# A change to a kernel

A Trainium2 kernel in Tile. Each change is traced through the code before it is run; then its result is given, and at the end why.

## The inputs

From the reference program:

~~~python
D_MODEL = 1024
BATCH = 1
SEQ = 512
DEPTH = 2
CHUNK = 64
N_A_LAYERS = DEPTH // 2
N_B_LAYERS = DEPTH - N_A_LAYERS
A_HEADS = 8
A_DQK = D_MODEL // 16
A_DV = D_MODEL // 8
A_QK = A_HEADS * A_DQK
A_V = A_HEADS * A_DV
A_IN = 2 * A_QK + 2 * A_V + 2 * A_HEADS
B_HEADS = 16
B_DH = D_MODEL // B_HEADS
B_DIM = B_HEADS * B_DH
LEFT_CHUNKS = 8
BAND = (LEFT_CHUNKS + 1) * CHUNK
MAX_REL = 256
N_REL = 2 * MAX_REL + 1
D_FF = -(-8 * D_MODEL // (3 * 256)) * 256
EPS = 1e-6
NEG_INIT = -1e30
DEPTH_2 = 1
HEAD_DIM = 64
DA_HEADS = 4
DA_QK = DA_HEADS * 2 * HEAD_DIM
DA_V = DA_HEADS * 2 * HEAD_DIM
NA_HEADS = 8
NA_W = NA_HEADS * HEAD_DIM
GRID_W = 64
NA_ROWS = 8
NA_COLS = 16
Q_BLOCK = 128
D_FF_2 = int(math.ceil(8 * D_MODEL / 3 / 256) * 256)
IN_COLS = 2 * DA_QK + DA_V + 3 * NA_W + 2 * D_MODEL
NEG = -1e30
_drawn_inputs = setup_inputs
def setup_inputs(seed=0):
    out = dict(first_inputs(seed))
    for name, value in second_inputs(seed + 1).items():
        if name != "x":
            out[name + "_2"] = value
    return out
def setup_inputs(seed=0):
    import zlib
    import numpy as np
    out = dict(_drawn_inputs(seed))
    spreads = {}
    factors = {'b_rel_bias': 3.807,
     'kv_norm_g': 3.245,
     'lambda_q1_2': 8.0,
     'subln_w_2': 3.631,
     'rpb_2': 4.007,
     'post_mix_w_2': 3.373,
     'pre_ffn_w_2': 3.435,
     'post_ffn_w_2': 4.84}
    for name, (base, spread) in spreads.items():
        noise = np.random.default_rng([zlib.crc32(name.encode()), seed]).standard_normal(out[name].shape)
        drawn = base * np.exp(spread * noise) if base else spread * noise
        out[name] = __import__('jax').numpy.asarray(drawn.astype(out[name].dtype))
    for name, factor in factors.items():
        out[name] = (out[name] * factor).astype(out[name].dtype)
    return out
~~~

## The kernel

This version passes the check below. Parts that the changes do not touch are left out, as marked.

~~~python
import numpy as np
from contextlib import ExitStack
import concourse.bass as bass
import concourse.tile as tile
from concourse import mybir
F32 = mybir.dt.float32
F32R = mybir.dt.float32r
I32 = mybir.dt.int32
AF = mybir.ActivationFunctionType
ALU = mybir.AluOpType
AX = mybir.AxisListType
T = 512
DM = 1024
KC = 8
FC = 22
EPS = 1e-6
NEGBIG = -1e30
NAF, NA2, NA3, NAH = 3, 2, 4, 6
# ... lines 19 to 30 stand in the diff
V_BG2 = 88
V_SUB = 104
V_BIF = 105
NV = 106
class Stream:
    def __init__(self, b, dram, raw_pool, hl_pool, load_ahead, split_ahead):
# ... lines 37 to 39 left out
        self.keys = []
        self.raw, self.hl = {}, {}
        self.n_load = self.n_split = 0
        self.place = {}
        self.hold = N_TILES
    def _load(self, upto):
        while self.n_load <= min(upto, N_TILES - 1):
# ... lines 47 to 51 left out
    def _split(self, upto):
        while self.n_split <= min(upto, self.hold, N_TILES - 1):
# ... lines 54 to 56 left out
            if n in self.place:
                hi, lo = self.place.pop(n)
            else:
                hi = self.hl_pool.tile([128, T], F32R, tag="whi", name=f"whi{n}")
                lo = self.hl_pool.tile([128, T], F32R, tag="wlo", name=f"wlo{n}")
# ... lines 62 to 73 left out
    def take(self, keys):
# ... lines 75 to 82 left out
        hi, lo = self.hl[n]
# ... lines 84 to 89 left out
    def add(self, label, gen, stage=0):
        self.q.append((label, gen, stage))
# ... lines 92 to 113 left out
class Builder:
    def __init__(self, tc, a):
        self.tc, self.nc, self.a = tc, tc.nc, a
    def mm(self, ps, l, r, start, stop):
        self.nc.tensor.matmul(ps, l, r, start=start, stop=stop)
# ... lines 119 to 125 left out
    def tmp(self, name):
        return self.tmp_pool.tile([128, T], F32, tag="tmp", name=self.nm(name))
# ... lines 128 to 153 left out
    def square_add(self, acc, src, first, scale=None, view=None):
# ... lines 155 to 216 left out
    def gain_square(self, m, ps, out, gain, cols=slice(0, T)):
# ... lines 218 to 227 left out
        for k, (wh, wl) in enumerate(blocks):
# ... lines 229 to 232 left out
        self.r4 = self.rstd_of(self.mean_sq([self.ss], ps), "rs")
# ... lines 234 to 236 left out
    def norm2_gen(self, ps):
# ... lines 238 to 241 left out
        self.r4 = self.small([128, 4], "r12")
        self.nc.vector.tensor_tensor(out=self.r4, in0=r1, in1=r2, op=ALU.mult)
        self.diag(self.r4, self.rb)
        self.diag(r1, self.ss2)
        yield
        self.bcast(self.rb, ps)
    def prep(self, hc, g, xh, xl):
        self.nc.scalar.activation(xh, hc, AF.Copy, scale=g)
        self.nc.vector.scalar_tensor_tensor(out=xl, in0=hc, scalar=g, in1=xh.bitcast(F32),
                                            op0=ALU.mult, op1=ALU.subtract)
    def vec(self, base, m):
        return self.vecs[:, base + m:base + m + 1]
    def unit_gen(self, keys, X, evac, ps=None):
        ps = ps if ps is not None else self.acc()
        n = len(keys)
        for k in range(n):
            wh, wl = self.st.take([keys[k]])
            self.mm3(ps, wh, wl, X[k][0], X[k][1], k == 0, k == n - 1)
            if k < n - 1:
                yield 1
        evac(ps)
        yield 1
# ... lines 264 to 266 left out
    def unit_mm(self, keys, X, ps):
        n = len(keys)
        for k in range(n):
# ... lines 270 to 286 stand in the diff
            evac(b, pss[b // 2][:, (b % 2) * 256:(b % 2) * 256 + 256])
        yield 2
    def group_gen(self, ms, keyf, X, evac, banks, n=KC):
        for k in range(n):
            for j, m in enumerate(ms):
                wh, wl = self.st.take([keyf(k, m)])
                self.mm3(banks[j], wh, wl, X[k][0], X[k][1], k == 0, k == n - 1)
            if k < n - 1:
                yield len(ms)
        for j, m in enumerate(ms):
            evac(m, banks[j])
        yield len(ms)
    def wkeys(self, name, m, n=KC):
        return [(name, k, m) for k in range(n)]
    def X(self, t=None):
        h, l = t if t is not None else (self.xh, self.xl)
        return [(h[:, k], l[:, k]) for k in range(h.shape[1])]
    @urgent(HP2)
    def scaled(self, ps, scale):
        t = self.tmp("ev")
        if scale is None:
# ... lines 308 to 325 left out
    def k_evac(self, k, scale=None):
        def f(ps):
            t = self.scaled(ps, scale)
            kh, kl = k
            for j, r, o in self.HALVES:
                self.nc.scalar.copy(kh[r, j], t[r])
# ... lines 332 to 335 left out
    def scores_qk(self, ps, q, k, j, qs, ks):
        r = self.HALVES[j][1]
        self.mm(ps, q[:, j, qs], k[0][:, j, ks], True, False)
        self.mm(ps, q[r, j, qs], k[1][r, ks], False, True)
    def scores_kq(self, ps, q, k, j, qs, ks):
        r = self.HALVES[j][1]
        self.mm(ps, k[0][:, j, ks], q[:, j, qs], True, False)
        self.mm(ps, k[1][r, ks], q[r, j, qs], False, True)
    def run(self):
        tc, nc, a = self.tc, self.nc, self.a
        self.uid = 0
        with ExitStack() as es:
            pool = lambda **k: es.enter_context(tc.tile_pool(**k))
            cp = self.cp = pool(name="const", bufs=1)
            self.tmp_pool = pool(name="tmp", bufs=4)
            self.sm_pool = pool(name="small", bufs=2)
            raw_pool = pool(name="raw", bufs=4)
            hl_pool = pool(name="hl", bufs=4)
            self.st = Stream(self, a["w"], raw_pool, hl_pool, 3, 2)
            self.h = cp.tile([128, KC, T], F32, name="h")
# ... lines 356 to 362 stand in the diff
            self.rb = cp.tile([128, T], F32, name="rb")
            self.ss = cp.tile([128, T], F32, name="ss")
            self.ss2 = cp.tile([128, T], F32, name="ss2")
            nc.gpsimd.dma_start(out=self.vecs, in_=a["vecs"])
            self.st._load(0)
            nc.sync.dma_start(out=self.h[:, 0], in_=a["x"][0])
            for c in range(1, KC):
# ... lines 370 to 376 stand in the diff
                if c < 3:
# ... lines 378 to 384 stand in the diff
            self.ffn("1", self.block2_evac())
            self.block2()
    def hot_init(self):
        z = self.tmp("hotz")
        nc = self.nc
        nc.gpsimd.memset(z, 0.0)
        nc.gpsimd.memset(z[:, 7:8], 1.0)
# ... lines 392 to 398 stand in the diff
        self.nc.scalar.copy(t[0:n], src)
        self.nc.vector.tensor_tensor(out=t[32:32 + n], in0=src, in1=t[0:n].bitcast(F32), op=ALU.subtract)
    def row_bcast(self, ps, t, r):
        self.mm(ps, self.pick[:, r:r + 1].to_broadcast([40, 128]), t, True, True)
    def onehot(self, r):
        return self.hot[:, 7 - r:7 - r + 128]
    def mlstm(self):
        tc, nc = self.tc, self.nc
        with ExitStack() as es:
# ... lines 408 to 412 left out
            pool2 = lambda **k: es2.enter_context(tc.tile_pool(reuse_waits="tile", **k))
            qkp = pool2(name="ml_qk", bufs=2)
            vp = pool2(name="ml_v", bufs=2)
# ... lines 416 to 420 left out
            hs = op.tile([128, KC, T], F32, name="hs")
            qk, vv = {}, {}
            fill = Fill()
            def q_unit(c):
                qk["q", c] = self.q_tile(qkp)
                yield from self.unit_gen(self.wkeys("a_w_in", c), X, self.q_evac(qk["q", c]))
            def k_unit(c):
                qk["k", c] = self.k_tiles(qkp)
                yield from self.unit_gen(self.wkeys("a_w_in", c + 4), X, self.k_evac(qk["k", c], 0.125))
            def v_unit(c):
# ... lines 431 to 433 left out
                def ev(b, ps):
# ... lines 435 to 439 left out
            def o_unit(h):
                def ev(ps):
# ... lines 442 to 444 left out
            def gates():
# ... lines 446 to 472 left out
                for d in range(1, 4):
                    for i in range(4 - d):
                        s = slice(i * 128, i * 128 + 128)
                        if d == 1:
                            bt = tot(i)
                        else:
                            bt = gp.tile([8, 1], F32, tag=f"gbt{d}{i}", name=f"gbt{d}{i}")
                            nc.vector.tensor_tensor(out=bt, in0=g["bt", d - 1, i], in1=tot(i + d - 1), op=ALU.add)
# ... lines 481 to 487 left out
            def gates2():
                tp = self.bank(psc, "sc")
                for b in range(4):
                    s = slice(b * 128, b * 128 + 128)
                    nc.tensor.transpose(tp[:, s], g["qv"][:, s], self.ident)
                qb = gp.tile([128, 4, 128], F32, name="gqb")
                nc.scalar.copy(qb.rearrange("p b c -> p (b c)"), tp)
                tp2 = self.bank(psc, "sc")
                for b in range(4):
                    nc.tensor.transpose(tp2[:, b * 8:b * 8 + 8], g["m"][:, b * 128:b * 128 + 128],
                                        self.ident[0:8, 0:8])
# ... lines 499 to 501 left out
            gate_ps, q_ps = self.bank(psc, "sc"), self.bank(psc, "sc")
# ... lines 503 to 510 left out
            qk["q", 0], qk["k", 0] = self.q_tile(qkp), self.k_tiles(qkp)
            k_ps = self.bank(psc, "sc")
            for _ in self.unit_mm(self.wkeys("a_w_in", 4), X, k_ps):
                pass
# ... lines 515 to 521 stand in the diff
            fill.pull(GA)
            self.q_evac(qk["q", 0])(q_ps)
            next(gg)
            fill.pull(GB)
            self.k_evac(qk["k", 0], 0.125)(k_ps)
            next(gg, None)
            for c in range(1, 4):
                fill.add(f"q{c}", q_unit(c), c - 1)
                fill.add(f"k{c}", k_unit(c), c - 1)
# ... lines 531 to 540 left out
            def S(h):
                q, k = qk["q", h // 2], qk["k", h // 2]
                bc = self.bank(psc, "sc")
# ... lines 544 to 546 left out
                for part in range(3):
                    sc = self.bank(psc, "sc")
# ... lines 549 to 604 left out
            def finalize(gr):
# ... lines 606 to 608 left out
                tp = self.bank(psc, "sc")
# ... lines 610 to 665 left out
            hh, hl = hp.tile([128, KC, T], F32R, name="hh"), hp.tile([128, KC, T], F32R, name="hl")
            XH = self.X((hh, hl))
            banks = [self.acc(), self.acc(), self.bank(psc, "sc"), self.bank(psc, "sc")]
            evac = self.res_evac(V_FFN0)
# ... lines 670 to 706 left out
    def ffn(self, w, evac, at=(2, 4), nb_pool=None, last=None):
        tc, nc = self.tc, self.nc
        with ExitStack() as es:
            pool = lambda **k: es.enter_context(tc.tile_pool(reuse_waits="tile", **k))
            ap = pool(name="ff_a" + w, bufs=1)
            pp = pool(name="ff_p" + w, bufs=8 if nb_pool is None else 6, space=bass.MemoryType.PSUM)
# ... lines 713 to 716 left out
            def ev(f, up, cols=slice(0, T)):
# ... lines 718 to 763 left out
            if at[1] > 8:
                for f, up in units[4:6]:
                    extra_banks.append(self.bank(pp, "pp"))
# ... lines 767 to 770 left out
            if last is not None:
                for f in range(2):
                    for up in (0, 1):
                        for half in range(2):
                            ev(f, up, self.HALF[half])(banks[2 * half + f][:, self.HALF[up]])
                banks = []
            for (f, up), ps in zip(units[4 - len(banks):], banks + extra_banks):
                ev(f, up)(ps)
            for f, up in units[4 + len(extra_banks):]:
                self.unit(self.wkeys(name(up), f), X, ev(f, up), ps=self.bank(pp, "pp"))
            XA = self.X((ah, al))
            if last is not None:
                self.st.pin(N_TILES - 6, [(self.xh[:, c], self.xl[:, c]) for c in range(6)])
            for m in range(KC if last is None else KC - 1):
                self.unit(self.wkeys("ffn_w_down" + w, m, FC), XA, lambda ps: evac(m, ps),
                          ps=self.bank(pp, "pp"))
            if last is not None:
                last(self.take_all(self.wkeys("ffn_w_down" + w, KC - 1, FC)), XA, pp)
    def pv_pair(self, ps, rows_out, dst, ps_name):
        nc = self.nc
        other = slice(64, 128) if rows_out.start == 0 else slice(0, 64)
# ... lines 792 to 814 stand in the diff
        nc.scalar.activation(p, p, AF.Exp, scale=-1.0, bias=mn[:, b:b + 1], accum_out=sm[:, b:b + 1])
    def softmax_scale(self, b, sm, krange, off, P):
# ... lines 817 to 836 stand in the diff
    def relpos(self):
        tc, nc, a = self.tc, self.nc, self.a
        with ExitStack() as es:
# ... lines 840 to 842 left out
            qp = pool(name="rp_q", bufs=2)
            kp = pool(name="rp_k", bufs=2)
            vp = pool(name="rp_v", bufs=2)
            pp = pool(name="rp_p", bufs=2)
            tp = pool(name="rp_t", bufs=1)
            bp = pool(name="rp_b", bufs=2)
            self.acc_pool = pool(name="rp_acc", bufs=3, space=bass.MemoryType.PSUM)
            psc = ptr = ppv = pool(name="rp_ps", bufs=5, space=bass.MemoryType.PSUM)
            kh = xp.tile([128, KC, T], F32R, name="xkh")
            kl = xp.tile([128, KC, T], F32R, name="xkl")
            y = yp.tile([128, KC, T], F32, name="rpy")
            XQ, XK = self.X(), self.X((kh, kl))
            qs, ks, vs = {}, {}, {}
            def q_unit(c):
                qs[c] = self.q_tile(qp)
                yield from self.unit_gen(self.wkeys("b_w_q", c), XQ, self.q_evac(qs[c], 0.125))
            def k_unit(c):
                ks[c] = self.k_tiles(kp)
                yield from self.unit_gen(self.wkeys("w_kv", c), XK, self.k_evac(ks[c]))
            def v_unit(j):
                yield from self.v64_unit("w_kv", 8 + 2 * j, XK, vp, vs, j)
            q_ps, k_ps = self.bank(psc, "sc"), self.bank(psc, "sc")
            norm = self.norm_gen(self.bank(ptr, "sc"))
            next(norm)
            for k, _ in enumerate(self.unit_mm(self.wkeys("b_w_q", 0), XQ, q_ps)):
                self.prep(self.h[:, k], self.vec(V_KV, k), kh[:, k], kl[:, k])
            next(norm)
            for k, _ in enumerate(self.unit_mm(self.wkeys("w_kv", 0), XK, k_ps)):
                pass
            next(norm, None)
            qs[0], ks[0] = self.q_tile(qp), self.k_tiles(kp)
            self.q_evac(qs[0], 0.125)(q_ps)
            self.k_evac(ks[0])(k_ps)
            fill = Fill()
            fill.add("v0", v_unit(0))
            fill.drain()
            for c in range(1, 8):
                fill.add(f"q{c}", q_unit(c), c - 1)
# ... lines 881 to 887 stand in the diff
            ptl = tp.tile([128, 1920], F32R, name="rp_ptl")
            def load_bias(h):
                t = bp.tile([128, T], F32, tag="rt", name=f"rt{h}")
                nc.sync.dma_start(out=t, in_=a["rt"][h])
                return t
            bias = {0: load_bias(0)}
            evac = self.res_evac(V_FFN1)
            XY = self.X((kh, kl))
            def tail_gen():
                banks = [self.acc() for _ in range(3)]
                for k in range(KC):
                    for m in range(3):
                        wh, wl = self.st.take([("b_w_o", k, m)])
                        self.mm3(banks[m], wh, wl, XY[k][0], XY[k][1], k == 0, k == KC - 1)
                        yield
                for m in range(3):
                    evac(m, banks[m])
# ... lines 905 to 917 left out
            for h in range(17):
                if h < 16:
# ... lines 920 to 924 left out
                    P[h] = pp.tile([128, 1280], F32, tag="p", name=f"rpp{h}")
                    mn, sm[h] = self.small([128, 4], "smn"), self.small([128, 4], "ssm")
                    bt = bias.pop(h)
                if h == 14:
                    fill.drain()
                    for i in range(6):
                        y_split(i)
# ... lines 932 to 938 stand in the diff
                        pull((RPF[c % 2] if h < 14 else RPT)[b])
                        if b >= RL:
                            self.softmax_scale(b - RL, sm[h], krange, off, P[h])
                if h < 16:
                    for b in range(4 - RL, 4):
                        self.softmax_scale(b, sm[h], krange, off, P[h])
# ... lines 945 to 947 left out
                if g >= 0:
                    c, rows = g // 2, slice(64 * (g % 2), 64 * (g % 2) + 64)
                    pv = self.bank(ppv, "sc")
                    v = vs[c // 2]
                    for i in range(4):
                        vi = v[:, i, g % 4].rearrange("p two d -> p (two d)")
                        r = slice(384 * i + 128 * i, 384 * i + T)
                        self.mm(pv[:, 128 * i:T], vi, pth[:, r], i == 0, False)
                        self.mm(pv[:, 128 * i:T], vi, ptl[:, r], False, i == 3)
                    self.pv_pair(pv, rows, y[rows, c], "rpy")
# ... lines 958 to 962 left out
            for m in range(3, 8):
                self.unit(self.wkeys("b_w_o", m), XY, lambda ps: evac(m, ps), ps=self.bank(psc, "sc"))
# ... lines 965 to 982 left out
    def block2(self):
        tc, nc, a = self.tc, self.nc, self.a
        with ExitStack() as es:
            x2p = es.enter_context(tc.tile_pool(name="b2_x", bufs=1, reuse_waits="tile"))
            x2 = x2p.tile([128, KC, T], F32, name="x2")
# ... lines 988 to 992 left out
            self.nb_pool = nes.enter_context(tc.tile_pool(name="b2_n", bufs=2, reuse_waits="tile",
# ... lines 994 to 1006 left out
            def last(blocks, X, pp):
                nbs = [self.bank(self.nb_pool, "nb") for _ in range(2)]
                norm = [self.norm_now([self.ss, self.ss2], nbs[i], i) for i in range(2)]
                for half in range(2):
                    ps = self.bank(pp, "pp")[:, self.HALF[0]]
                    for k, _ in enumerate(self.half_mm(blocks, X, ps, half)):
# ... lines 1013 to 1016 left out
                    self.gain_square(KC - 1, ps, z[:, KC - 1], V_PO2, self.HALF[half])
# ... lines 1018 to 1023 left out
    def mixers(self, x2):
        tc, nc, a = self.tc, self.nc, self.a
        with ExitStack() as es:
            pool = lambda **k: es.enter_context(tc.tile_pool(reuse_waits="tile", **k))
# ... lines 1028 to 1033 stand in the diff
            def q_unit(key, m):
                qs[key] = self.q_tile(qp)
                yield from self.unit_gen(self.wkeys(W, m), X, self.q_evac(qs[key], 0.125))
            def k_unit(key, m):
                ks[key] = self.k_tiles(qp)
                yield from self.unit_gen(self.wkeys(W, m), X, self.k_evac(ks[key]))
            def v128_unit(j):
                v = vp.tile([128, 4, T], F32R, tag="v", name=self.nm("v128"))
                vs["a", j] = v
                def ev(b, ps):
                    r = self.r4[:, b:b + 1]
# ... lines 1045 to 1047 left out
                                                   op0=ALU.mult, op1=ALU.subtract)
                yield from self.vquarter_gen(W, 8 + 2 * j, X, ev)
            def gate_unit(j, m):
                def ev(ps):
# ... lines 1052 to 1065 stand in the diff
            pb = pool(name="df_pb", bufs=1, space=bass.MemoryType.PSUM)
# ... lines 1067 to 1075 stand in the diff
            nc.scalar.activation(le, le, AF.Exp)
            lam = tp.tile([128, 1], F32, name="lam")
            nc.vector.tensor_scalar(out=lam, in0=le[:, 0:1], scalar1=le[:, 1:2], scalar2=0.8 - 0.6,
                                    op0=ALU.subtract, op1=ALU.add)
            sub = tp.tile([128, 1], F32, name="sub")
            nc.vector.tensor_scalar(out=sub, in0=self.vecs[:, V_SUB:V_SUB + 1], scalar1=1.0 - (0.8 - 0.6),
                                    scalar2=None, op0=ALU.mult)
            q_ps, k_ps = self.bank(psc, "sc"), self.bank(psc, "sc")
            norm = self.norm2_gen(self.bank(ptr, "sc"))
            next(norm)
            for k, _ in enumerate(self.unit_mm(self.wkeys(W, 0), X, q_ps)):
                pass
            next(norm)
            for k, _ in enumerate(self.unit_mm(self.wkeys(W, 4), X, k_ps)):
                if k == 4:
                    next(norm)
            v0 = v128_unit(0)
# ... lines 1093 to 1095 left out
            qs["a", 0], ks["a", 0] = self.q_tile(qp), self.k_tiles(qp)
            self.q_evac(qs["a", 0], 0.125)(q_ps)
            self.k_evac(ks["a", 0])(k_ps)
            for _ in v0:
                pass
            self.bcast(self.ss2, self.bank(ptr, "sc"))
            for m in range(KC):
                nc.vector.scalar_tensor_tensor(
# ... lines 1104 to 1109 stand in the diff
                fill.add(f"ak{c}", k_unit(("a", c), 4 + c), c - 1)
                if c == 1:
                    fill.add("av1", v128_unit(1))
                else:
                    gate(c - 2)
            for c in range(4):
# ... lines 1116 to 1122 stand in the diff
            ptl = tp.tile([128, 4, T], F32R, name="df_ptl")
            o = self.h
            st = {}
            def load_bias(n):
                t = bp.tile([128, T], F32, tag="bias", name=f"dfb{n}")
                nc.sync.dma_start(out=t, in_=a["dist"][n // 4, n % 4])
                return t
            bias = {0: load_bias(0)}
            def S(n):
# ... lines 1132 to 1138 left out
                bt = bias.pop(n)
                mn, sm = self.small([128, 2], "dmn"), self.small([128, 2], "dsm")
                p = [p0p.tile([128, T], F32, tag="p", name=f"dfp0_{n}"),
                     p1p.tile([128, T], F32, tag="p", name=f"dfp1_{n}")]
                q, k = qs["a", h], ks["a", h]
                bs = slice(128 * b, 128 * b + 128)
                scs = []
                for j in range(2):
                    sc = self.bank(psc, "sc")
                    self.scores_qk(sc, q, k, j, bs, slice(0, T))
                    scs.append(sc)
# ... lines 1150 to 1167 left out
            def Tr(n):
                h, b = divmod(n, 4)
                p = st.pop(n)[0][0]
                tr = self.bank(ptr, "sc")
# ... lines 1172 to 1178 left out
            def PV(h):
                v = vs["a", h // 2]
                cs = 128 * (h % 2)
                pv = self.bank(psc, "sc")
# ... lines 1183 to 1212 left out
            rows = tp.tile([4, T], F32, name="dfrows")
            nc.scalar.copy(rows, st["row"][0:4])
            fill.pull(4)
            t4 = self.bank(ptr, "sc")
            for b in range(4):
                nc.tensor.transpose(t4[:, b * 4:b * 4 + 4], rows[:, b * 128:b * 128 + 128], self.ident[0:4, 0:4])
# ... lines 1219 to 1223 left out
            tb = self.bank(ptr, "sc")
            for b in range(4):
                nc.tensor.transpose(tb[0:4, b * 128:b * 128 + 128], r[:, b], self.ident)
            self.rows_split(cc, tb[0:4])
            fill.pull(4)
            for h in range(4):
                bc = self.bank(ptr, "sc")
                self.row_bcast(bc, cc, h)
                nc.vector.scalar_tensor_tensor(out=o[:, h], in0=bc, scalar=sub, in1=o[:, h],
                                               op0=ALU.mult, op1=ALU.mult)
    def neigh(self, fill, qs, ks, vs):
        tc, nc, a = self.tc, self.nc, self.a
        with ExitStack() as es:
            pool = lambda **k: es.enter_context(tc.tile_pool(reuse_waits="tile", **k))
            pp = pool(name="na_p", bufs=2)
            tp = pool(name="na_t", bufs=1)
# ... lines 1240 to 1253 stand in the diff
            for h in range(9):
                if h < 8:
                    c = h // 2
                    fill.stage = 4 + c
                    for l in (f"bq{c}", f"bk{c}", f"bv{c // 2}"):
# ... lines 1259 to 1272 stand in the diff
                    fill.pull(NAF if h < NAH else NA2)
                    if h < 8 and b >= RL:
                        self.softmax_scale(b - RL, sm[h], krange, off, P[h])
                if h < 8:
                    for b in range(4 - RL, 4):
                        self.softmax_scale(b, sm[h], krange, off, P[h])
                fill.pull(4 if h < 8 else NA3)
                if g >= 0:
# ... lines 1281 to 1292 stand in the diff
        tc, nc = self.tc, self.nc
        with ExitStack() as es:
            pool = lambda **k: es.enter_context(tc.tile_pool(reuse_waits="tile", **k))
            yp = pool(name="br_y", bufs=1)
            gp = pool(name="br_g", bufs=3)
            pp = pool(name="br_p", bufs=6, space=bass.MemoryType.PSUM)
            yh, yl = yp.tile([128, KC, T], F32R, name="yh"), yp.tile([128, KC, T], F32R, name="yl")
            mh, ml = yp.tile([128, KC, T], F32R, name="mh"), yp.tile([128, KC, T], F32R, name="ml")
# ... lines 1301 to 1305 left out
            def gates(m):
                out = []
                for j in range(2):
                    ps = self.bank(pp, "pp")
                    for _ in self.unit_mm(self.wkeys("w_in_2", 24 + m + 8 * j), X, ps):
                        pass
                    t = self.tmp("gt")
# ... lines 1313 to 1370 left out
def _arrays(i, keys):
    f = np.float32
    A = {}
    A["x"] = np.ascontiguousarray(i["x"][0].T).reshape(KC, 128, T)
    W = {"a_w_in": i["a_w_in"][0], "a_w_out": i["a_w_out"][0], "b_w_q": i["b_w_q"][0], "w_kv": i["w_kv"],
         "b_w_o": i["b_w_o"][0], "w_in_2": i["w_in_2"][0], "w_branch_a_2": i["w_branch_a_2"][0],
         "w_branch_b_2": i["w_branch_b_2"][0], "w_out_2": i["w_out_2"][0]}
    for n, (g, u, d) in {"0": ("ffn_w_gate", "ffn_w_up", "ffn_w_down"),
# ... lines 1379 to 1381 left out
        W["ffn_w_gate" + n], W["ffn_w_up" + n], W["ffn_w_down" + n] = i[g][l], i[u][l], i[d][l]
    gate = np.zeros((DM, 128), f)
    gate[:, 0:8] = i["a_w_in"][0][:, 3072:3080]
    gate[:, 32:40] = i["a_w_in"][0][:, 3080:3088]
    W["a_w_gate"] = gate
    w = np.zeros((N_TILES, 128, T), f)
    for n, (name, k, m) in enumerate(keys):
        t, o = divmod(n, 4)
        w[t, :, o * 128:o * 128 + 128] = W[name][k * 128:k * 128 + 128, m * 128:m * 128 + 128]
    A["w"] = w
    v = np.zeros((128, NV), f)
# ... lines 1393 to 1396 left out
                    (V_SUB, i["subln_w_2"][0])):
        c = _chunks(g)
        v[:, base:base + c.shape[1]] = c
# ... lines 1400 to 1406 stand in the diff
    rt = np.asarray(i["b_rel_bias"][0])[:, np.clip(p - (x - 384), -256, 256) + 256]
    rt = np.where((p < 64) & (x >= 448), f(NEGBIG), rt)
    A["rt"] = np.ascontiguousarray(rt, f)
    pos = np.arange(T).reshape(8, 64).T.reshape(-1)
    dist = np.abs(pos[:, None] - pos[None, :]).astype(f).reshape(4, 128, T)
    slopes = np.array([2.0 ** (-2.0 * (h + 1)) for h in range(4)], f)
# ... lines 1413 to 1419 stand in the diff
        ok = (kc >= cs) & (kc < cs + 16)
        b = rpb[:, kr - r + 7, np.clip(kc - c + 15, 0, 30)]
# ... lines 1422 to 1429 stand in the diff
    i = {n: np.asarray(v) for n, v in inputs.items()}
    nc = bacc.Bacc("TRN2", target_bir_lowering=False, num_devices=1)
    a = {n: nc.dram_tensor(f"in_{n}", s, F32, kind="ExternalInput").ap() for n, s in _SHAPES.items()}
    a["out"] = nc.dram_tensor("out_t", (KC, 128, T), F32, kind="ExternalOutput").ap()
# ... lines 1434 to 1436 left out
    assert len(b.st.keys) == N_BLOCKS
    arrays = {f"in_{n}": v for n, v in _arrays(i, b.st.keys).items()}
    r = run_bass_kernel_spmd(nc, [arrays], core_ids=[0])
    o = np.asarray(r.results[0]["out_t"]).reshape(DM, 64, 8)
    return np.ascontiguousarray(o.transpose(2, 1, 0).reshape(1, T, DM))
~~~

## The check

Each version is built for the chip and then run in the instruction-level simulator with its race detector on. The run must end, and the outputs must be finite and agree with the reference within bounds. A version can fail by a data race, a semaphore race, a deadlock, NaN or inf, wrong values, a read of memory that it has not written, or a refusal by the build. The simulator fills memory that was never written with NaN and refuses most reads of bytes that still belong to an earlier tile. Tile gives a tile its slot at its first write; tiles of one tag take their slots in the order in which the code first writes them, while other ready work may be reordered; a deadlock over slots is found when the kernel is built. The race detector takes semaphore waits and drains, with what follows from them, as order. Queue order serves between TensorE's matmuls and transposes, except in the row-tile case below; on another engine it does not order a compute instruction's write after an earlier compute instruction's read, whatever the distance. It also counts as data races, when nothing orders them, two engines on one PSUM bank and 32-partition quadrant, reads included; two matmuls from different row tiles of one tiling mode into one bank and quadrant; and two Pool instructions in which different Q7 cores both read or both write the same 16 partitions, the cores being counted from each operand's start partition. A wait on an engine's compute instruction covers its earlier compute instructions. Most reads of SBUF or PSUM bytes last written under another tensor's name are refused, padding included.

## Change 1, to the kernel above

~~~diff
--- before.py
+++ after.py
@@ -19,12 +19,13 @@
 NAG = 8
 GF = 1
 NGB = 6
+P0, P1 = 4, 2
 RPF = ((2, 2, 2, 2, 6), (1, 1, 1, 1, 5))
 RPT, RPE = (1, 1, 1, 1, 3), 6
 GA, GB = 4, 4
 NL, HA, HB, HC, HD, HE, HF = 3, 3, 13, 2, 6, 4, 11
 RL = 1
-ML1, ML2 = 3, 8
+ML1, ML2 = 2, 10
 N_BLOCKS = 2552
 N_TILES = N_BLOCKS // 4
 V_MIX0, V_MIX1, V_KV, V_FFN0, V_FFN1, V_FIN, V_PRE2, V_PM2, V_PF2, V_PO2, V_GH = (8 * i for i in range(11))
@@ -270,17 +271,17 @@
             wh, wl = self.st.take([keys[k]])
             self.mm3(ps, wh, wl, X[k][0], X[k][1], k == 0, k == n - 1)
             yield 1
-    def vquarter_gen(self, name, m0, X, evac):
+    def vquarter_gen(self, name, m0, X, evac, tokens=None):
+        tokens = tokens or (lambda k, b: [x[:, b * 128:b * 128 + 128] for x in X[k]])
         pss = [self.acc(), self.acc()]
         for k in range(KC):
             wh, wl = self.st.take([(name, k, m0), (name, k, m0 + 1)])
-            xh, xl = X[k]
             for b in range(4):
                 o = pss[b // 2][:, (b % 2) * 256:(b % 2) * 256 + 256]
-                s = slice(b * 128, b * 128 + 128)
-                self.mm(o, xh[:, s], wh, k == 0 and b % 2 == 0, False)
-                self.mm(o, xh[:, s], wl, False, False)
-                self.mm(o, xl[:, s], wh, False, k == KC - 1 and b % 2 == 1)
+                xh, xl = tokens(k, b)
+                self.mm(o, xh, wh, k == 0 and b % 2 == 0, False)
+                self.mm(o, xh, wl, False, False)
+                self.mm(o, xl, wh, False, k == KC - 1 and b % 2 == 1)
             if k < KC - 1:
                 yield 2
         for b in range(4):
@@ -356,7 +357,8 @@
             self.xh = cp.tile([128, KC, T], F32R, name="xh")
             self.xl = cp.tile([128, KC, T], F32R, name="xl")
             self.vecs = cp.tile([128, NV], F32, name="vecs")
-            self.ident = cp.tile([128, 128], F32, name="ident")
+            consts = cp.tile([128, 136], F32, name="consts")
+            self.ident = consts[:, 0:128]
             self.ones = cp.tile([128, 128], F32, name="ones")
             self.pick = cp.tile([40, 8], F32R, name="pick")
             self.hot = cp.tile([128, 2 * 8 - 1 + 128 - 8], F32R, name="hot")
@@ -370,7 +372,7 @@
                 nc.sync.dma_start(out=self.h[:, c], in_=a["x"][c])
                 if c % 3 == 0:
                     self.st._load(c // 3)
-            nc.gpsimd.dma_start(out=self.ident, in_=a["consts"][:, 0:128])
+            nc.gpsimd.dma_start(out=consts, in_=a["consts"])
             nc.vector.memset(self.ones, 1.0)
             self.hot_init()
             for c in range(KC):
@@ -378,7 +380,7 @@
                     self.st._split(c)
                 self.prep(self.h[:, c], self.vec(V_MIX0, c), self.xh[:, c], self.xl[:, c])
                 self.square_add(self.ss, self.h[:, c], c == 0)
-            nc.vector.tensor_tensor(out=self.pick, in0=self.ident[0:40, 0:8], in1=self.ident[0:40, 32:40], op=ALU.add)
+            nc.scalar.copy(self.pick, consts[0:40, 128:136])
             self.mlstm()
             self.ffn("0", self.res_evac(V_MIX1))
             self.relpos()
@@ -392,7 +394,7 @@
         nc.scalar.copy(self.hot, z[:, 0:self.hot.shape[1]])
     def rows_tile(self, pool, name, zero):
         t = pool.tile([40, T], F32R, name=name)
-        self.nc.scalar.copy(t, zero[0:40])
+        self.nc.vector.tensor_copy(t, zero[0:40])
         return t
     def rows_split(self, t, src):
         n = src.shape[0]
@@ -515,7 +517,7 @@
             fill.add("v0", v_unit(0))
             fill.add("o0", o_unit(0))
             zero = self.tmp("gzero")
-            nc.gpsimd.memset(zero, 0.0)
+            nc.vector.memset(zero, 0.0)
             g["ar"], cc = self.rows_tile(gp, "gar", zero), self.rows_tile(gp, "mlcc", zero)
             gg = gates()
             next(gg)
@@ -792,23 +794,23 @@
         t = self.tmp(ps_name)
         nc.scalar.copy(t[rows_out], ps[other])
         nc.vector.tensor_tensor(out=dst, in0=ps[rows_out], in1=t[rows_out], op=ALU.add)
-    def v64_unit(self, name, m0, X, vp, store, key):
+    def v64_unit(self, name, m0, X, vp, store, key, tokens=None, r4=None):
         v = vp.tile([128, 4, 4, 2, 64], F32R, tag="v", name=self.nm("v64"))
         store[key] = v
         def ev(b, ps):
-            r = self.r4[:, b:b + 1]
+            r = (self.r4 if r4 is None else r4)[:, b:b + 1]
             p4 = ps.rearrange("p (h d) -> p h d", h=4)
             self.nc.scalar.activation(v[:, b, :, 0], p4, AF.Copy, scale=r)
             self.nc.vector.scalar_tensor_tensor(out=v[:, b, :, 1], in0=p4, scalar=r,
                                                 in1=v[:, b, :, 0].bitcast(F32),
                                                 op0=ALU.mult, op1=ALU.subtract)
-        yield from self.vquarter_gen(name, m0, X, ev)
+        yield from self.vquarter_gen(name, m0, X, ev, tokens)
     def softmax_block(self, b, q, k, j, krange, off, P, bias, psc, mn, sm):
         nc = self.nc
         lo, hi = krange(b)
-        w = 128 * (hi - lo)
+        w = hi - lo
         sc = self.bank(psc, "sc")
-        self.scores_qk(sc[:, 0:w], q, k, j, slice(128 * b, 128 * b + 128), slice(128 * lo, 128 * hi))
+        self.scores_qk(sc[:, 0:w], q, k, j, slice(128 * b, 128 * b + 128), slice(lo, hi))
         p = P[:, off[b]:off[b] + w]
         nc.vector.tensor_tensor_reduce(out=p, in0=sc[:, 0:w], in1=bias(b), scale=-1.0, scalar=3e38,
                                        op0=ALU.add, op1=ALU.min, accum_out=mn[:, b:b + 1])
@@ -817,20 +819,17 @@
         nc = self.nc
         rs = self.small([128, 1], f"srs{b}")
         lo, hi = krange(b)
-        p = P[:, off[b]:off[b] + 128 * (hi - lo)]
+        p = P[:, off[b]:off[b] + hi - lo]
         with self.tc.high_priority(HP2):
             nc.vector.reciprocal(rs, sm[:, b:b + 1])
         nc.gpsimd.tensor_scalar(out=p, in0=p, scalar1=rs, scalar2=1.0, op0=ALU.mult, op1=ALU.mult)
-    def transpose_block(self, b, P, krange, off, pth, ptl, stride, ptr):
+    def transpose_block(self, P, cols, pth, ptl, first, stride, ptr):
         nc = self.nc
-        lo, hi = krange(b)
-        n = hi - lo
+        n = len(cols)
         tr = self.bank(ptr, "sc")
-        for i in range(n):
-            nc.tensor.transpose(tr[:, 128 * i:128 * i + 128], P[:, off[b] + 128 * i:off[b] + 128 * i + 128],
-                                self.ident)
-        s0 = stride * lo + 128 * b
-        v = lambda t: t[:, s0:s0 + stride * n].rearrange("p (i x) -> p i x", x=stride)[:, :, 0:128]
+        for i, c in enumerate(cols):
+            nc.tensor.transpose(tr[:, 128 * i:128 * i + 128], P[:, c:c + 128], self.ident)
+        v = lambda t: t[:, first:first + stride * n].rearrange("p (i x) -> p i x", x=stride)[:, :, 0:128]
         src = tr[:, 0:128 * n].rearrange("p (i x) -> p i x", x=128)
         nc.scalar.copy(v(pth), src)
         nc.vector.tensor_tensor(out=v(ptl), in0=src, in1=v(pth).bitcast(F32), op=ALU.subtract)
@@ -881,7 +880,7 @@
                 fill.add(f"k{c}", k_unit(c), c - 1)
                 if c % 2 and c < 7:
                     fill.add(f"v{(c + 1) // 2}", v_unit((c + 1) // 2), c - 1)
-            krange = lambda b: (0, b + 1)
+            krange = lambda b: (0, 128 * b + 128)
             off = (0, 128, 384, 768)
             P, sm = {}, {}
             pth = tp.tile([128, 1920], F32R, name="rp_pth")
@@ -932,7 +931,7 @@
                 g = h - 1
                 for b in range(4):
                     if g >= 0:
-                        self.transpose_block(b, P[g], krange, off, pth, ptl, 384, ptr)
+                        self.transpose_block(P[g], [off[b] + 128 * i for i in range(b + 1)], pth, ptl, 128 * b, 384, ptr)
                     if h < 16:
                         self.softmax_block(b, qs[c], ks[c], h % 2, krange, off, P[h],
                                            lambda b: bt[:, 384 - 128 * b:T], psc, mn, sm[h])
@@ -1028,6 +1027,7 @@
             self.acc_pool = pool(name="m2_acc", bufs=3, space=bass.MemoryType.PSUM)
             qp = pool(name="m2_q", bufs=2)
             vp = pool(name="m2_v", bufs=2)
+            wp = pool(name="m2_w", bufs=1)
             X = self.X()
             W = "w_in_2"
             qs, ks, vs = {}, {}, {}
@@ -1052,14 +1052,14 @@
                     nc.vector.tensor_tensor(out=self.gst[:, j], in0=ps, in1=self.rb, op=ALU.mult)
                 yield from self.unit_gen(self.wkeys(W, m), X, ev)
             fill = Fill()
-            self.diff(X, W, x2, fill, qs, ks, vs, qp, q_unit, k_unit, v128_unit, vp, gate_unit)
+            self.diff(X, W, x2, fill, qs, ks, vs, wp, qp, q_unit, k_unit, v128_unit, vp, gate_unit)
             self.neigh(fill, qs, ks, vs)
-    def diff(self, X, W, x2, fill, qs, ks, vs, qp, q_unit, k_unit, v128_unit, vp, gate_unit):
+    def diff(self, X, W, x2, fill, qs, ks, vs, wp, qp, q_unit, k_unit, v128_unit, vp, gate_unit):
         tc, nc, a = self.tc, self.nc, self.a
         with ExitStack() as es:
             pool = lambda **k: es.enter_context(tc.tile_pool(reuse_waits="tile", **k))
-            p0p = pool(name="df_0", bufs=5)
-            p1p = pool(name="df_1", bufs=3)
+            p0p = pool(name="df_0", bufs=P0)
+            p1p = pool(name="df_1", bufs=P1)
             tp = pool(name="df_t", bufs=1)
             bp = pool(name="df_b", bufs=2)
             psc = ptr = pool(name="df_ps", bufs=4, space=bass.MemoryType.PSUM)
@@ -1067,9 +1067,9 @@
             zero = self.tmp("dfzero")
             nc.gpsimd.memset(zero, 0.0)
             cc = self.rows_tile(tp, "dfcc", zero)
-            lv = tp.tile([128, 256], F32, name="lv")
+            lt = self.tmp("lt")
+            lv, lp = lt[:, 0:256], lt[:, 256:384]
             nc.scalar.dma_start(out=lv, in_=a["lam"])
-            lp = tp.tile([128, 128], F32, name="lp")
             nc.vector.tensor_tensor(out=lp, in0=lv[:, 0:128], in1=lv[:, 128:256], op=ALU.mult)
             le = tp.tile([128, 2], F32, name="le")
             nc.vector.tensor_reduce(out=le, in_=lp.rearrange("p (a b) -> p a b", a=2), op=ALU.add, axis=AX.X)
@@ -1104,6 +1104,20 @@
                     out=x2[:, m].rearrange("p (c r) -> p c r", r=8),
                     in0=self.h[:, m].rearrange("p (r c) -> p c r", c=64), scalar=self.vec(V_FIN, m),
                     in1=self.ss2.rearrange("p (c r) -> p c r", r=8), op0=ALU.mult, op1=ALU.mult)
+            xw = [wp.tile([128, KC, 128], F32R, name="xw" + n) for n in "hl"]
+            for t, x in zip(xw, (self.xh, self.xl)):
+                for s in (slice(0, 64), slice(T - 64, T)):
+                    o = slice(0, 64) if s.start == 0 else slice(64, 128)
+                    nc.gpsimd.tensor_scalar(out=t[:, :, o], in0=x[:, :, s].bitcast(F32), scalar1=1.0, scalar2=1.0,
+                                            op0=ALU.mult, op1=ALU.mult)
+            r4w = wp.tile([128, 4], F32, name="r4w")
+            for o, ob, i, ib in ((0, (0, 3), 64, (0, 3)), (64, (0, 3), 0, (1, 4)), (0, (3, 4), 0, (0, 1)),
+                                 (64, (3, 4), 64, (3, 4))):
+                nc.vector.tensor_copy(r4w[o:o + 64, ob[0]:ob[1]], self.r4[i:i + 64, ib[0]:ib[1]])
+            def tokens(k, b):
+                if b == 3:
+                    return [t[:, k] for t in xw]
+                return [x[:, 64 + 128 * b:192 + 128 * b] for x in X[k]]
             gate = lambda j: fill.add(f"g{j}", gate_unit(j, 24 + j // 2 + 8 * (j % 2)))
             for c in range(1, 4):
                 fill.add(f"aq{c}", q_unit(("a", c), c), c - 1)
@@ -1116,7 +1130,7 @@
                 fill.add(f"bq{c}", q_unit(("b", c), 12 + c), 3 + c)
                 fill.add(f"bk{c}", k_unit(("b", c), 16 + c), 3 + c)
                 if c % 2 == 0:
-                    fill.add(f"bv{c // 2}", self.v64_unit(W, 20 + c, X, vp, vs, ("b", c // 2)), 3 + c)
+                    fill.add(f"bv{c // 2}", self.v64_unit(W, 20 + c, X, vp, vs, ("b", c // 2), tokens, r4w), 3 + c)
             for j in range(2, NAG):
                 gate(j)
             pth = tp.tile([128, 4, T], F32R, name="df_pth")
@@ -1240,14 +1254,18 @@
             bp = pool(name="na_b", bufs=2)
             psc = ptr = ppv = pool(name="na_ps", bufs=5, space=bass.MemoryType.PSUM)
             y = self.h
-            krange = lambda b: (max(0, b - 1), min(3, b + 1) + 1)
-            off = (0, 256, 640, 1024)
-            boff = (0, 256, 256, 640)
-            pth = tp.tile([128, 1408], F32R, name="na_pth")
-            ptl = tp.tile([128, 1408], F32R, name="na_ptl")
+            krange = lambda b: (max(0, 128 * b - 64), min(T, 128 * b + 192))
+            off = (0, 192, 448, 704)
+            boff = (0, 192, 192, 448)
+            cut = ((0, 64), (0, 128), (0, 128), (0, 64))
+            whole, top, low = slice(0, 128), slice(0, 64), slice(64, 128)
+            products = ((0, whole, 128, 384, 0), (2, whole, 640, 896, 256), (3, top, 0, 128, 0),
+                        (1, whole, 384, 640, 128), (3, low, 896, 1024, 384))
+            pth = tp.tile([128, 1024], F32R, name="na_pth")
+            ptl = tp.tile([128, 1024], F32R, name="na_ptl")
             P, sm = {}, {}
             def load_bias(h):
-                t = bp.tile([128, 896], F32, tag="nb", name=f"nab{h}")
+                t = bp.tile([128, 640], F32, tag="nb", name=f"nab{h}")
                 nc.sync.dma_start(out=t, in_=a["nab"][h])
                 return t
             bias = {0: load_bias(0)}
@@ -1259,14 +1277,14 @@
                         fill.need(l)
                     if h < 7:
                         bias[h + 1] = load_bias(h + 1)
-                    P[h] = pp.tile([128, 1280], F32, tag="p", name=f"nap{h}")
+                    P[h] = pp.tile([128, 896], F32, tag="p", name=f"nap{h}")
                     mn, sm[h] = self.small([128, 4], "smn"), self.small([128, 4], "ssm")
                     bt = bias.pop(h)
-                    bf = lambda b: bt[:, boff[b]:boff[b] + 128 * (krange(b)[1] - krange(b)[0])]
+                    bf = lambda b: bt[:, boff[b]:boff[b] + krange(b)[1] - krange(b)[0]]
                 g = h - 1
                 for b in range(4):
                     if g >= 0:
-                        self.transpose_block(b, P[g], krange, off, pth, ptl, 256, ptr)
+                        self.transpose_block(P[g], [off[b] + x for x in cut[b]], pth, ptl, 256 * b, 128, ptr)
                     if h < 8:
                         self.softmax_block(b, qs["b", c], ks["b", c], h % 2, krange, off, P[h], bf,
                                            psc, mn, sm[h])
@@ -1281,12 +1299,11 @@
                     c, rows = g // 2, slice(64 * (g % 2), 64 * (g % 2) + 64)
                     pv = self.bank(ppv, "sc")
                     v = vs["b", c // 2]
-                    for n, i in enumerate((0, 3, 1, 2)):
-                        lo, hi = krange(i)
-                        vi = v[:, i, g % 4].rearrange("p two d -> p (two d)")
-                        r = slice(256 * i + 128 * lo, 256 * i + 128 * hi)
-                        self.mm(pv[:, 128 * lo:128 * hi], vi, pth[:, r], n == 0, False)
-                        self.mm(pv[:, 128 * lo:128 * hi], vi, ptl[:, r], False, n == 3)
+                    for n, (i, keys, lo, hi, o) in enumerate(products):
+                        vi = v[keys, i, g % 4].rearrange("p two d -> p (two d)")
+                        out = pv[:, o:o + hi - lo]
+                        self.mm(out, vi, pth[keys, lo:hi], n == 0, False)
+                        self.mm(out, vi, ptl[keys, lo:hi], False, n == 4)
                     self.pv_pair(pv, rows, y[rows, 4 + c], "nay")
             fill.drain()
     def branches(self, x2):
@@ -1400,7 +1417,7 @@
     v[0:8, V_BIF] = i["a_b_gate"][0][0:8]
     v[32:40, V_BIF] = i["a_b_gate"][0][8:16]
     A["vecs"] = v
-    A["consts"] = np.eye(128, dtype=f)
+    A["consts"] = np.concatenate([np.eye(128, dtype=f), (np.arange(128)[:, None] % 32 == np.arange(8)).astype(f)], axis=1)
     lam = [i[f"lambda_{n}_2"][0] for n in ("q1", "q2", "k1", "k2")]
     A["lam"] = np.ascontiguousarray(np.broadcast_to(np.concatenate(lam), (128, 256)))
     p, x = np.arange(128)[:, None], np.arange(T)[None, :]
@@ -1413,7 +1430,7 @@
     A["dist"] = np.ascontiguousarray(-slopes[:, None, None, None] * dist[None])
     rpb = np.asarray(i["rpb_2"][0])
     parts = []
-    for c0, k0, nk in ((0, 0, 256), (16, 0, 384), (48, 32, 256)):
+    for c0, k0, nk in ((0, 0, 192), (16, 8, 256), (48, 40, 192)):
         p, x = np.arange(128)[:, None], np.arange(nk)[None, :]
         c, r, kc, kr = c0 + p // 8, p % 8, k0 + x // 8, x % 8
         cs = np.clip(c - 8, 0, 48)
@@ -1422,8 +1439,8 @@
         parts.append(np.where(ok, b, f(NEGBIG)))
     A["nab"] = np.ascontiguousarray(np.concatenate(parts, axis=2), f)
     return A
-_SHAPES = {"x": (KC, 128, T), "w": (N_TILES, 128, T), "vecs": (128, NV), "consts": (128, 128), "lam": (128, 256),
-           "rt": (16, 128, T), "dist": (4, 4, 128, T), "nab": (8, 128, 896)}
+_SHAPES = {"x": (KC, 128, T), "w": (N_TILES, 128, T), "vecs": (128, NV), "consts": (128, 136), "lam": (128, 256),
+           "rt": (16, 128, T), "dist": (4, 4, 128, T), "nab": (8, 128, 640)}
 def kernel(**inputs):
     import concourse.bacc as bacc
     from concourse.bass_utils import run_bass_kernel_spmd
~~~

### Trace

1. The diff, in order.
- Constants: `P0, P1 = 4, 2`; `ML1, ML2` become 2, 10.
- `vquarter_gen`: the stationary slices come from `tokens(k, b)`.
- `consts` [128,136] replaces `ident`; `ident` is a view; one DMA fills it.
- `pick`: ScalarE copy of `consts[0:40, 128:136]`.
- `rows_tile`: VectorE copy into F32R; `gzero` memset moves to VectorE.
- `v64_unit`: takes `tokens`, `r4`.
- `softmax_block`, `softmax_scale`: `krange` in elements.
- `transpose_block`: column list, `first`, `stride`.
- relpos: calls adapted.
- `mixers`: new pool `m2_w`. `diff`: `df_0` 5→4 slots, `df_1` 3→2; `lv`, `lp` in a `tmp` tile.
- New `xw`, `r4w`, `tokens`.
- `neigh`: new ranges, `cut`, `products`, smaller tiles, PV matmuls into `pv` with partition slices.
- Host: `consts`, `nab` parts and shapes.

2. `pick`. Old row p, column j: `ident[p, j] + ident[p, 32+j]`, which is 1 for p = j or p = 32+j. New: `p % 32 == j`; rows 0–39 give the same ones. The DMA writes all of `consts` before the copy. Same values.

3. `rows_tile` and `gzero`. VectorE already writes F32R tiles in `prep` (`out=xl`); `tensor_copy` is another opcode with a 4-byte SBUF output on partitions 0–39. The memset and the copy are now neighbours on VectorE; the Trainium skill, "VectorE: DVE Perf Modes", warns that a same-engine read-after-write needs a semaphore, and Tile tracks it through the tile `zero`.

4. `vquarter_gen` default. `tokens(k, b)` gives `[xh[:, 128b:128b+128], xl[...]]`, the old slices. Flags untouched.

5. relpos. `krange(b) = (0, 128b+128)`, w = 128, 256, 384, 512, as before. Old `s0 = 384*0 + 128*b`; new `first = 128*b`, columns `off[b] + 128*i` for i ≤ b. For b = 3: end 384 + 384·4 = 1920, the tile width. Identical.

6. `lt`. `lv` is columns 0:256 (DMA), `lp` 256:384 (VectorE), both written before they are read; `le` reduces `lp`. The slot of tag `tmp` (4 slots) is freed after the reduce, which depends on no later `tmp` tile. No cycle there.

7. `df_0` = 4, `df_1` = 2. `S(n)` takes one tile of each; `Tr(n)` pops `p[0]`. The loop that sets the lag between `S` and `Tr` is left out, as are the uses of `ML1, ML2`; neither is judged.

8. `xw`. Columns 0:64 take tokens 0:64, columns 64:128 take tokens 448:512, all 128 partitions in and out, SBUF only, so legal for GpSimd and each core stays on its own partitions. `tokens(k, b)` for b = 0, 1, 2 gives tokens 64:192, 192:320, 320:448; b = 3 gives `xw`. So V block 3 holds keys 0:64 on partitions 0–63 and keys 448:512 on 64–127.

9. `r4w`. Old `r4[p, b]` belongs to token 128b+p. New column b < 3, partition p < 64: token 128b+64+p = `r4[64+p, b]`, copy (0,(0,3),64,(0,3)). Partition 64+p: token 128(b+1)+p = `r4[p, b+1]`, copy (64,(0,3),0,(1,4)). Column 3: `r4[0:64, 0]` and `r4[64:128, 3]`. All 128×4 elements are written, from the `r12` tile of `norm2_gen`. Each copy has one input; start partitions 0 and 64.

10. `neigh` ranges. `krange`: (0,192), (64,320), (192,448), (320,512); widths 192, 256, 256, 192; `off` ends at 704+192 = 896. Bias: 192+256+192 = 640. Key = 8·kc + kr. Block 0: c 0–15, cs 0–7, kc up to 22, inside 0–23. Block 1: c 16–31, cs 8–23, kc 8–38, `k0` = 8 → key 64. Block 2 is block 1 shifted by 16 columns, unclipped (cs 24–39), so it shares `boff` 192. Block 3: cs 40–48, kc 40–63, `k0` = 40 → key 320. The bands fit.

11. Transposes. Each reads 128 columns of `P`: b = 0 columns 0:128 and 64:192; b = 3 columns 704:832 and 768:896; all written by the softmax. `pth` columns:
- 0:128 keys 0–127, 128:256 keys 64–191 (queries 0:128)
- 256:384 keys 64–191, 384:512 keys 192–319 (queries 128:256)
- 512:640 keys 192–319, 640:768 keys 320–447 (queries 256:384)
- 768:896 keys 320–447, 896:1024 keys 384–511 (queries 384:512)

12. `products`, values. n=0: V0 (64–191) × 128:384 → `pv` 0:256. n=1: V2 (320–447) × 640:896 → 256:512. n=2: V3 top (0–63) × rows 0–63 of 0:128 → 0:128. n=3: V1 (192–319) × 384:640 → 128:384. n=4: V3 low (448–511) × rows 64–127 of 896:1024 → 384:512. Each query block gets its band exactly once. Written-bits: n=0 with `start` clears the bank on all four quadrants (M = 128) and writes 0:256; n=1's first matmul finds clear bits and overwrites 256:512; the rest add. The arithmetic is right.

13. Do these matmuls share a bank from different row tiles? The order on TensorE, all into the one bank `pv`, all 128 output partitions:
- n=0, 1: K = 128, rows 0–127.
- n=2: `v[top]`, `pth[top]`, `ptl[top]`, K = 64 from partition 0.
- n=3: K = 128.
- n=4: `v[low]`, `pth[low]`, `ptl[low]`, K = 64 from partition 64.

The Trainium skill, "TensorE: Matmul & The Clock Gate", says the row of the tile position follows the operands' start partition, so n=2 is row tile 0 and n=4 row tile 64 of the same 64-row mode. The Trainium skill, "PSUM — Partial Sum Buffer", says two TensorE writes from different row tiles of one tiling mode into one bank and quadrant collide, even on other columns, and that software must synchronise them. The old loop used K = 128 only, so this pair is new; `scores_qk` puts one 64-row tile per bank, each `j` with its own `sc`.

14. What orders n=2 before n=4? The check accepts TensorE queue order except across row tiles. The placement of the full-array n=3 between them opens a chain: n=2 → n=3 and n=3 → n=4 are pairs of different tiling modes, where queue order serves, and n=3 accumulates on no column of n=2 but occupies rows of both tiles. Matmuls start and finish in program order, and n=3 streams through rows 0–63 after n=2 and rows 64–127 before n=4, so n=2 and n=4 cannot be in the array together. Tile keeps n=3 before n=4 only by dependency: n=3 writes 128:384 and n=4 writes 384:512, disjoint columns, but both are writes of the one tile `pv` in one bank, issued in code order. No semaphore wait stands between n=2 and n=4: `ptl` columns 896:1024, read by n=4, were written before the PV loop and wait on nothing from n=2. Whether the detector carries queue order through a full-array matmul, the Trainium skill does not say. By the check's wording the pair itself is counted when no wait or drain orders it.

15. Space. `m2_w` adds 2×4 KiB plus `r4w`; `df_0` and `df_1` give back 4 KiB, `lv` and `lp` 1.5 KiB; `neigh` shrinks by 3+3+2 KiB. The total cannot be formed from the printed lines.

16. Weighing. Indices, values and first writes all close (steps 2–12). Two places stay open: the slot counts of step 7, undecidable here, and the row-tile pair of steps 13–14, met at every head from g = 0. The separating full-array matmul `(1, whole, 384, 640, 128)` stands exactly between the two half tiles, and both of its links are ordered by queue order, so the chain n=2 → n=3 → n=4 is the line that closes the riskiest new access. The forecast is a pass, with a PSUM bank race on `pv` as the most likely failure and a slot deadlock behind it.

Verdict before the run: it passes the check (chance of passing: 57 in 100).

### Result

The version failed with a data race.

~~~text
PsumBankConflict: PSUM bank conflict (core 0): PE WRITE(sc_1000_12612) and the earlier PE WRITE(sc_1000_12612) both use PSUM bank 3, partitions 0-31, and nothing orders them: the earlier instruction is PE instruction #6672 and engine PE is only synchronized with PE instructions through #6657. PSUM collision: two Tensor Engine matmuls from different row tiles (stationary operands at SBUF partitions 0 and 64, tiling mode 64x128) write the same PSUM bank quadrant (partitions 0-127 and 0-127) without ordering. The PE array runs different row tiles of one tiling mode concurrently; on trn2 this is NRT error 1004 (PSUM_COLLISION) at 4 or more fp32 columns per matmul and silently wrong sums at 1-2 columns.
Prior Instruction I-12618 :  PE Matmult out=[dt.float32@sc_1000_12612_set:[[512, 128], [1, 128]]] in=[dt.float32r@na_ptl_12424_set:[[1024, 64], [1, 128]], dt.float32r@v64_937_12137_set+1536:[[2048, 64], [1, 128]]] start_tensor_calc=False stop_tensor_calc=False tile_size=(64, 128) tile_position=(0, 0)  update:S[PE_49]++1
Current Instruction I-12621 :  PE Matmult out=[dt.float32@sc_1000_12612_set+384:[[512, 128], [1, 128]]] in=[dt.float32r@na_pth_12423_set+66432:[[1024, 64], [1, 128]], dt.float32r@v64_937_12137_set+132608:[[2048, 64], [1, 128]]] start_tensor_calc=False stop_tensor_calc=False tile_size=(64, 128) tile_position=(64, 0) 
~~~

## Trying a fix

Steps 13 and 14 name this pair. I-12618 is the `ptl` matmul of `(3, top, 0, 128, 0)`, position (0, 0); I-12621 is the `pth` matmul of `(3, low, 896, 1024, 384)`, position (64, 0). Both write `sc_1000_12612`, unordered past #6657. Each row tile needs its own bank.

~~~diff
--- before.py
+++ after.py
@@ -792,5 +792,5 @@
         nc = self.nc
         other = slice(64, 128) if rows_out.start == 0 else slice(0, 64)
-        t = self.tmp(ps_name)
+        t = self.tmp(ps_name)[:, 0:ps.shape[1]]
         nc.scalar.copy(t[rows_out], ps[other])
         nc.vector.tensor_tensor(out=dst, in0=ps[rows_out], in1=t[rows_out], op=ALU.add)
@@ -1260,6 +1260,6 @@
             cut = ((0, 64), (0, 128), (0, 128), (0, 64))
             whole, top, low = slice(0, 128), slice(0, 64), slice(64, 128)
-            products = ((0, whole, 128, 384, 0), (2, whole, 640, 896, 256), (3, top, 0, 128, 0),
-                        (1, whole, 384, 640, 128), (3, low, 896, 1024, 384))
+            products = (((0, whole, 128, 384, 0), (3, top, 0, 128, 0), (1, whole, 384, 512, 128)),
+                        ((2, whole, 640, 896, 0), (3, low, 896, 1024, 128), (1, whole, 512, 640, 0)))
             pth = tp.tile([128, 1024], F32R, name="na_pth")
             ptl = tp.tile([128, 1024], F32R, name="na_ptl")
@@ -1298,12 +1298,13 @@
                 if g >= 0:
                     c, rows = g // 2, slice(64 * (g % 2), 64 * (g % 2) + 64)
-                    pv = self.bank(ppv, "sc")
                     v = vs["b", c // 2]
-                    for n, (i, keys, lo, hi, o) in enumerate(products):
-                        vi = v[keys, i, g % 4].rearrange("p two d -> p (two d)")
-                        out = pv[:, o:o + hi - lo]
-                        self.mm(out, vi, pth[keys, lo:hi], n == 0, False)
-                        self.mm(out, vi, ptl[keys, lo:hi], False, n == 4)
-                    self.pv_pair(pv, rows, y[rows, 4 + c], "nay")
+                    for half, parts in enumerate(products):
+                        pv = self.bank(ppv, "sc")[:, 0:256]
+                        for n, (i, keys, lo, hi, o) in enumerate(parts):
+                            vi = v[keys, i, g % 4].rearrange("p two d -> p (two d)")
+                            out = pv[:, o:o + hi - lo]
+                            self.mm(out, vi, pth[keys, lo:hi], n == 0, False)
+                            self.mm(out, vi, ptl[keys, lo:hi], False, n == 2)
+                        self.pv_pair(pv, rows, y[rows, 4 + c, 256 * half:256 * half + 256], "nay")
             fill.drain()
     def branches(self, x2):
~~~

Queries 0:256 and 256:512 now have separate banks, one holding only row tile 0, the other only row tile 64. A full-array `start` matmul writes all 256 columns of each bank, and V1 is split at query 256. Reuse of a bank waits for `pv_pair`. No slots are added; each head takes one more `sc` tile and one more `tmp` tile, both released by their own evacuation. A hidden later fault is the main remaining risk. Chance of passing: 85 in 100.

The patched version passed the check.

The run confirms that separate banks for `top` and `low` remove the fault; the patched version was not run on a chip. The patch cures it and keeps the narrower bands. It gives up the single bank: V1 is split in two, and `pv_pair` runs twice per head. "One holding only row tile 0, the other only row tile 64" is true of the 64-row matmuls alone: each bank also takes full-array matmuls. "Each row tile needs its own bank" is too strong: a wait between the two, or products over all 128 rows, would also do.

## Why change 1 failed

The rule that decides is in the Trainium skill, "PSUM — Partial Sum Buffer": two TensorE writes from different row tiles of one tiling mode into one bank and quadrant need synchronisation by software, whichever columns they write. Queue order does not supply it, and in the check the full-array matmuls between them gave no order either. The old loop was safe because its matmuls into `pv` all took 128 rows.

The message gives NRT error 1004 on trn2 for such a pair at 4 or more fp32 columns per matmul; both matmuls here write 128.

The trace in hindsight. Step 13 found the right pair. Step 14 then argued it away: "so n=2 and n=4 cannot be in the array together". It assumed that queue order carries from n=2 through the full-array n=3 to n=4. Starting and finishing in program order does not exclude overlap, so the quoted sentence was unsupported.

The same step recorded "No semaphore wait stands between n=2 and n=4" and "the pair itself is counted when no wait or drain orders it". That already gave a failure by a PSUM bank race. Step 16 overrode it with "the chain n=2 → n=3 → n=4 is the line that closes the riskiest new access", although a chain of queue order is neither a wait nor a drain. The key ranges and products of steps 11 and 12 hold, and the patched version keeps them, with the V1 product split at query 256.

To carry over. When a change slices matmul operands to fewer rows at different start partitions, as here to 64 rows at 0 and 64, check whether two row tiles of one tiling mode write the same PSUM bank and quadrant. If they do, a wait or drain between them, outputs in separate banks or quadrants, or products over all 128 rows instead would do; a full-array matmul queued in between does not count as order in the check.
